# A change to a kernel

A Trainium2 kernel in raw Bass. Each change is traced through the code before it is run; then its result is given, and at the end why.

## The inputs

From the reference program:

~~~python
D_MODEL = 1024
BATCH = 1
SEQ = 512
DEPTH = 2
MLA_HEADS = 4
MLA_Q_RANK = 256
MLA_KV_RANK = 128
MLA_NOPE = 64
MLA_ROPE = 32
MLA_V = 64
MLA_Q_BLOCK = 128
SC_WIDTH = 256
SC_KERNEL = 3
CF_WIDTH = 256
CF_KERNEL = 31
GQ_HEADS = 4
GQ_KV_HEADS = 2
GQ_HEAD_DIM = 64
WINDOW = 128
BLOCK = 128
ROPE_THETA = 10000.0
N_EXPERTS = 16
EXPERT_FF = 1024
EC_CAPACITY_FACTOR = 2
LN_EPS = 1e-5
RMS_EPS = 1e-6
DEEPNORM_ALPHA = (2 * DEPTH) ** 0.25
DEEPNORM_BETA = (8 * DEPTH) ** -0.25
NEG_INF = -1e30
IN_SPLITS = (MLA_Q_RANK, MLA_KV_RANK, MLA_ROPE,
             SC_WIDTH, SC_WIDTH, SC_WIDTH,
             CF_WIDTH, CF_WIDTH,
             GQ_HEADS * GQ_HEAD_DIM, GQ_KV_HEADS * GQ_HEAD_DIM, GQ_KV_HEADS * GQ_HEAD_DIM)
D_IN = sum(IN_SPLITS)
D_MIX = MLA_HEADS * MLA_V + SC_WIDTH + CF_WIDTH + GQ_HEADS * GQ_HEAD_DIM
kernel_name = "hybrid_parallel_mla_conv_swa_ecmoe_encoder"
_drawn_inputs = setup_inputs
def setup_inputs(seed: int = 0) -> dict:
    key = jax.random.key(seed)
    ks = jax.random.split(key, 24)
    L = DEPTH
    x = jax.random.normal(ks[0], (BATCH, SEQ, D_MODEL), jnp.float32)
    offset = jax.random.randint(ks[1], (BATCH, 1), 0, 1024, dtype=jnp.int32)
    positions = (offset + jnp.arange(SEQ, dtype=jnp.int32)[None, :]).astype(jnp.int32)
    return {
        "x": x,
        "positions": positions,
        "w_in": _normal(ks[2], (L, D_MODEL, D_IN), D_MODEL ** -0.5),
        "q_norm_g": 1.0 + _normal(ks[3], (L, MLA_Q_RANK), 0.02),
        "w_uq": _normal(ks[4], (L, MLA_Q_RANK, MLA_HEADS * (MLA_NOPE + MLA_ROPE)), MLA_Q_RANK ** -0.5),
        "kv_norm_g": 1.0 + _normal(ks[5], (L, MLA_KV_RANK), 0.02),
        "w_ukv": _normal(ks[6], (L, MLA_KV_RANK, MLA_HEADS * (MLA_NOPE + MLA_V)), MLA_KV_RANK ** -0.5),
        "sconv_w": _normal(ks[7], (L, SC_KERNEL, SC_WIDTH), SC_KERNEL ** -0.5),
        "cconv_w": _normal(ks[8], (L, CF_KERNEL, CF_WIDTH), CF_KERNEL ** -0.5),
        "cconv_b": _normal(ks[9], (L, CF_WIDTH), 0.02),
        "cnorm_g": 1.0 + _normal(ks[10], (L, CF_WIDTH), 0.02),
        "cnorm_b": _normal(ks[11], (L, CF_WIDTH), 0.02),
        "sink": _normal(ks[12], (L, GQ_HEADS), 0.5),
        "w_out": _normal(ks[13], (L, D_MIX, D_MODEL), DEEPNORM_BETA * D_MIX ** -0.5),
        "ln1_g": 1.0 + _normal(ks[14], (L, D_MODEL), 0.02),
        "ln1_b": _normal(ks[15], (L, D_MODEL), 0.02),
        "w_router": _normal(ks[16], (L, D_MODEL, N_EXPERTS), D_MODEL ** -0.5),
        "b_router": _normal(ks[17], (L, N_EXPERTS), 0.01),
        "w_gate": _normal(ks[18], (L, N_EXPERTS, D_MODEL, EXPERT_FF), D_MODEL ** -0.5),
        "w_up": _normal(ks[19], (L, N_EXPERTS, D_MODEL, EXPERT_FF), D_MODEL ** -0.5),
        "w_down": _normal(ks[20], (L, N_EXPERTS, EXPERT_FF, D_MODEL), DEEPNORM_BETA * EXPERT_FF ** -0.5),
        "ln2_g": 1.0 + _normal(ks[21], (L, D_MODEL), 0.02),
        "ln2_b": _normal(ks[22], (L, D_MODEL), 0.02),
    }
def setup_inputs(seed=0):
    import zlib
    import numpy as np
    out = dict(_drawn_inputs(seed))
    spreads = {}
    factors = {'q_norm_g': 8.0,
     'kv_norm_g': 8.0,
     'cconv_b': 8.0,
     'cnorm_g': 8.0,
     'cnorm_b': 8.0,
     'sink': 29.314,
     'b_router': 8.0}
    for name, (base, spread) in spreads.items():
        noise = np.random.default_rng([zlib.crc32(name.encode()), seed]).standard_normal(out[name].shape)
        drawn = base * np.exp(spread * noise) if base else spread * noise
        out[name] = __import__('jax').numpy.asarray(drawn.astype(out[name].dtype))
    for name, factor in factors.items():
        out[name] = (out[name] * factor).astype(out[name].dtype)
    return out
~~~

## The kernel

This version passes the check below. Parts that the changes do not touch are left out, as marked.

~~~python
from contextlib import ExitStack
import concourse.bass as bass
import numpy as np
from concourse import mybir
F32 = mybir.dt.float32
F32R = mybir.dt.float32r
I32 = mybir.dt.int32
I16 = mybir.dt.int16
U32 = mybir.dt.uint32
ALU = mybir.AluOpType
ACT = mybir.ActivationFunctionType
AX_X = mybir.AxisListType.X
P = 128
DEPTH, D, S = 2, 1024, 512
KD = D // P
NT = S // P
MLA_H, NOPE, ROPE, VD = 4, 64, 32, 64
QK = NOPE + ROPE
Q_RANK, KV_RANK = 256, 128
GQ_H, GQ_D = 4, 64
SC_K, CF_K, CF_W = 3, 31, 256
N_EXP, FF, CAP = 16, 1024, 64
PAIRS = N_EXP // 2
LN_EPS, RMS_EPS = 1e-5, 1e-6
ALPHA = (2 * DEPTH) ** 0.25
MLA_SCALE = float(QK) ** -0.5
GQ_SCALE = float(GQ_D) ** -0.5
CF_G, CF_A, SC_C, SC_H, SC_B, KV, GQK, QLAT, GQQ, GQV, KROPE = 0, 2, 4, 6, 8, 10, 11, 12, 14, 16, 17
N_IN = 18
IN_SLOTS = N_IN // 2
RING = 16
SLOT = 2 * FF
HI_AT = IN_SLOTS
X_HI_AT = HI_AT + 2
WOUT_AT = X_HI_AT + 2
LN1_AT = WOUT_AT + D // P // 2
MOE_AT = LN1_AT + 1
PAIR_CHUNKS = 3 * KD
LN2_AT = MOE_AT + PAIRS * PAIR_CHUNKS
CHUNKS = -(-(LN2_AT + 1) // RING) * RING
BODY_PAIRS = 2
assert BODY_PAIRS * PAIR_CHUNKS % RING == 0
def loads(slot, last):
    return sum(n % RING == slot and not HI_AT <= n < WOUT_AT for n in range(min(last, LN2_AT) + 1))
PAR = {}
_at = 0
for _name, _n in (("sconv", 2 * SC_K), ("cconv", 2 * CF_K), ("cconv_b", 2), ("cnorm_g", 2), ("cnorm_b", 2),
                  ("q_g", 2), ("kv_g", 1), ("sink", GQ_H), ("b_router", N_EXP)):
    PAR[_name] = _at
    _at += _n
N_PAR = _at
IDENT, ONES, ROT_A, ROT_D, BAND, FREQ = 0, P, 2 * P, 3 * P, 4 * P, 4 * P + 3 * P
N_CONST = FREQ + 1
TWO_PI_1 = 6.28125
TWO_PI_2 = float(np.float32(np.floor((2 * np.pi - TWO_PI_1) * 2**20) / 2**20))
TWO_PI_3 = float(np.float32(2 * np.pi - TWO_PI_1 - TWO_PI_2))
ROUND = 1.5 * 2.0**23
PI_BELOW = 3.1415925
TILE_ORDER = (0, 2, 1, 3)
def bank_uses():
    order = []
    for place, t in enumerate(TILE_ORDER):
        for half in range(2):
            order.append((("xT", t, half), 4 + (2 * place + half) % 4))
    for i in range(N_IN):
        order.append((("in", i), i % 4))
        if i == QLAT + 1:
            order += [(("ssq", 0), 4), (("mean",), 6), (("rotD", 0), 7)]
        if i == GQQ + 1:
            order += [(("ssq", 1), 5)]
        if i == GQV:
            order += [(("rotD", 1), 4), (("rotD", 2), 6)]
    order += [(("var",), 7), (("gvT",), 5)]
    order += [(("qup", h), 4 + h) for h in range(MLA_H)]
    order += [(("kup", 0), 4), (("kup", 1), 5), (("vup", 0), 6), (("vup", 1), 7)]
    order += [(("rotQ",), 6), (("rotK",), 2)]
    order += [(("YD", 0), 5), (("YD", 1), 6)]
    for i in range(NT * GQ_H):
        order += [(("SD", i), (0, 1, 4, 7)[i % 4]), (("TD", i), 2 + i % 2)]
    order += [(("YA", 0), 4), (("YA", 1), 7)]
    for i in range(NT * MLA_H):
        order += [(("SA", i), (0, 1, 5, 6)[i % 4]), (("TA", i), 2 + i % 2)]
    for t in range(NT):
        order += [(("mix", t, n), (2 * t + n) % 4) for n in range(2)]
        order += [(("x1T", t, half), 4 + half) for half in range(2)]
    order += [(("logits",), 6), (("affT",), 7), (("slotT",), 6)]
    place, count = {}, [0] * 8
    for name, bank in order:
        place[name] = (bank, count[bank])
        count[bank] += 1
    first = list(count)
    pair = [(("xsT", half), 6 + half) for half in range(2)]
    pair += [(("G", n), n) for n in range(2)] + [(("U", n), 2 + n) for n in range(2)]
    pair += [(("hT", half), 6 + half) for half in range(2)]
    pair += [(("O", n), 4 + n) for n in range(2)]
    pair += [(("Y", t, n), 6 + n) for t in range(NT) for n in range(2)]
    for name, bank in pair:
        place[name] = (bank, count[bank])
        count[bank] += 1
    per_pair = [c - f for c, f in zip(count, first)]
    total = [f + PAIRS * q for f, q in zip(first, per_pair)]
    return place, per_pair, total
USES, PER_PAIR, PER_LAYER = bank_uses()
def trunk(nc, x_in, positions, w_in, w_uq, w_ukv, w_router, params, w_out, ln1, ln2, w_gate, w_up, w_down,
          consts, iota, out):
    x1_rows = nc.dram_tensor("x1_rows", (S, D), F32, kind="Internal").ap()
    with ExitStack() as ctx:
        def sb(name, shape, dt=F32):
            return ctx.enter_context(nc.sbuf_tensor(name, shape, dt))
        def sem(name):
            return ctx.enter_context(nc.semaphore(name))
        with nc.sbuf_tensor("w_lo", [P, IN_SLOTS, SLOT], F32R) as w_lo, \
                nc.sbuf_tensor("w_hi", [P, 2, SLOT], F32R) as w_hi, \
                nc.sbuf_tensor("x_hi", [P, KD, S], F32R) as x_hi:
# ... lines 115 to 119 left out
        par = sb("par", [P, N_PAR])
        wq = sb("wq", [P, 2, MLA_H * QK])
        wkv = sb("wkv", [P, MLA_H * (NOPE + VD)])
        wr = sb("wr", [P, KD, N_EXP])
        X = sb("X", [P, NT, D])
        with nc.sbuf_tensor("x_low", [P, KD, S], F32R) as x_lo:
# ... lines 126 to 136 left out
        def view(flat, at, *shape):
            n = int(np.prod(shape))
            v = flat[:, at:at + n]
            if len(shape) == 2:
                v = v.rearrange("p (a b) -> p a b", b=shape[1])
            return v
# ... lines 143 to 149 left out
        pt_a = view(Xf, 0, 4, S)
        pt_d = view(Xf, 0, GQ_H, 3 * P)
        p_d = view(Xf, 2048, GQ_H, 3 * P)
        p_a = view(Xf, 2048, 4, S)
        tmp_d = view(Xf, 2048, 3, S)
        Qh = view(work, 0, MLA_H, S)
        Kh = view(work, 2048, MLA_H, S)
        mix = view(work, 4096, 8, S)
        YA, YB, YC, YD = 0, 2, 4, 6
        qlat = view(work, 8192, 2, S)
        V = view(work, 8192, NT, MLA_H * VD)
# ... lines 161 to 171 left out
        G = view(work, 10240, S)
# ... lines 173 to 186 left out
        slot_f = stat[:, 160:168]
        slot_gate = stat[:, 168:176]
        c_rms, c_ln = stat[:, 176:177], stat[:, 177:178]
        aff = view(work, 7168 + 384, NT, N_EXP)
        banks = [ctx.enter_context(nc.psum_tensor(f"bank{i}", [P, 512], F32)) for i in range(8)]
        slot_full = [sem(f"slot_full{i}") for i in range(RING)]
        chunk_free = sem("chunk_free")
        bank_full = [sem(f"bank_full{i}") for i in range(8)]
        bank_free = [sem(f"bank_free{i}") for i in range(8)]
        consts_in, x_in_sem, pos_in = sem("consts_in"), sem("x_in_sem"), sem("pos_in")
        params_in = sem("params_in")
        x_hi_ready, w_hi_ready, w_lo0_ready, w_lo_ready = (
            sem(n) for n in ("x_hi_ready", "w_hi_ready", "w_lo0_ready", "w_lo_ready"))
        small_ready = sem("small_ready")
        x_ready, x_stored, x_back = sem("x_ready"), sem("x_stored"), sem("x_back")
        angles_ready, sines_ready, trig_ready = sem("angles_ready"), sem("sines_ready"), sem("trig_ready")
        prod_ready, sconv_ready, yb_ready = sem("prod_ready"), sem("sconv_ready"), sem("yb_ready")
        cconv_ready, cdev_ready, csq_ready = sem("cconv_ready"), sem("cdev_ready"), sem("csq_ready")
        rnorm_ready, lat_ready, z_ready, th_ready, yc_ready = (
            sem(n) for n in ("rnorm_ready", "lat_ready", "z_ready", "th_ready", "yc_ready"))
        rot_d_out, rope_d_ready = sem("rot_d_out"), sem("rope_d_ready")
        cos_a_done, rope_a_ready = sem("cos_a_done"), sem("rope_a_ready")
        dmax_ready, dexp_done, dp_ready, pvd_done = (
            sem(n) for n in ("dmax_ready", "dexp_done", "dp_ready", "pvd_done"))
        amax_ready, ap_ready, pva_done = sem("amax_ready"), sem("ap_ready"), sem("pva_done")
        var_ready, rstd_ready = sem("var_ready"), sem("rstd_ready")
        x1_ready, x1_stored, y_init = sem("x1_ready"), sem("x1_stored"), sem("y_init")
        nmr_ready, centred, gained, biased = (sem(n) for n in ("nmr_ready", "centred", "gained", "biased"))
        lsub_ready, lexp_done, aff_ready, slots_ready, route_ready = (
            sem(n) for n in ("lsub_ready", "lexp_done", "aff_ready", "slots_ready", "route_ready"))
        cur_ready = sem("cur_ready")
        xs_full = [sem(f"xs_full{i}") for i in range(2)]
        g_ready = sem("g_ready")
        dve_step, act_step, pool_step = sem("dve_step"), sem("act_step"), sem("pool_step")
        passed = {e: sem(f"passed_{e}") for e in ("dve", "act", "pool", "pe")}
        def at(lay, per_layer, n):
            return lay * per_layer + n
        def bank_count(name, lay, more, pair):
            bank, nth = USES[name]
            if isinstance(pair, int) and pair == 0:
                return bank, lay * PER_LAYER[bank] + (nth + more)
            return bank, lay * PER_LAYER[bank] + pair * PER_PAIR[bank] + (nth + more)
        def full(eng, name, lay, pair=0):
            bank, n = bank_count(name, lay, 1, pair)
            eng.wait_ge(bank_full[bank], n)
        def read_out(eng, name, lay, pair=0):
            bank, n = bank_count(name, lay, 2, pair)
            eng.wait_ge(bank_free[bank], n)
        def before(eng, name, lay, pair=0):
            bank, n = bank_count(name, lay, 1, pair)
            eng.wait_ge(bank_free[bank], n)
        def B(name):
            return banks[USES[name][0]]
        def fullsem(name):
            return bank_full[USES[name][0]]
        def freesem(name):
            return bank_free[USES[name][0]]
        class Steps:
            def __init__(self, eng, s):
                self.eng, self.sem, self.n = eng, s, 0
            def did(self, ins):
                ins.then_inc(self.sem, 1)
                self.n += 1
            def wait(self):
                self.eng.wait_ge(self.sem, self.n)
            def restart(self):
                self.eng.drain()
                self.eng.sem_clear(self.sem)
                self.n = 0
        block = ctx.enter_context(nc.Block())
        @block.sync
        def _(sp):
            sp.dma_start(cst[:], consts).then_inc(consts_in, 16)
            sp.dma_start(slot_iota[:], iota).then_inc(consts_in, 16)
            with sp.Fori(0, DEPTH) as lay:
                for n in [*range(HI_AT), *range(WOUT_AT, LN1_AT + 1)]:
                    sp.wait_ge(chunk_free, at(lay, CHUNKS, n + 1))
                    slot = n % RING
                    if n < HI_AT:
                        src, dst = w_in[lay, n], ring[:, slot]
                    elif n < LN1_AT:
                        k = 2 * (n - WOUT_AT)
                        src = w_out[lay, k * P:(k + 2) * P].rearrange("(c p) f -> p c f", p=P)
# ... lines 270 to 285 left out
        def slot_in(eng, lay, n, body=0):
            slot = n % RING
            count = lay * (16 * loads(slot, CHUNKS)) + 16 * loads(slot, n)
            if not isinstance(body, int):
                count = count + body * (16 * BODY_PAIRS * PAIR_CHUNKS // RING)
            eng.wait_ge(slot_full[slot], count)
        @block.tensor
        def _(pe):
            mm = nc.tensor.matmul
            def transposed(name, lay, src, n_blocks, pair=0, retire=0):
                before(pe, name, lay, pair)
                for c in range(n_blocks):
                    ins = nc.tensor.transpose(B(name)[:, c * P:(c + 1) * P], src[:, c * P:(c + 1) * P], ident)
                    if c == 0 and retire:
                        ins.then_inc(chunk_free, retire)
                ins.then_inc(fullsem(name), 1)
# ... lines 302 to 308 left out
            with pe.Fori(0, DEPTH) as lay:
# ... lines 310 to 317 left out
                def w_parts(n):
                    return [a.rearrange("p (c f) -> p c f", c=KD) for a in (w_hi[:, n % 2], w_lo[:, n])]
                def project(i, passes, first=True, last=True):
                    n, fc = i // 2, i % 2
                    hi, lo = w_parts(n)
                    for number, (w, x) in enumerate(passes):
                        w, x = (hi, lo)[w], (x_hi, x_lo)[x]
                        for k in range(KD):
                            ins = mm(B(("in", i))[:, :], w[:, k, fc * P:(fc + 1) * P], x[:, k, :],
                                     start=(first and number == 0 and k == 0),
                                     stop=(last and number == len(passes) - 1 and k == KD - 1))
                            if fc == 0 and number == 0 and k == 0 and i > 0:
                                ins.then_inc(chunk_free, 1)
                    return ins
                HI_HI, HI_LO, LO_HI = (0, 0), (0, 1), (1, 0)
# ... lines 333 to 380 left out
                def window(n):
                    return max(n - 1, 0), min(n + 2, NT)
                def d_scores(i):
                    n, h = divmod(i, GQ_H)
                    lo, hi = window(n)
                    rows = slice(64 * (h // 2), 64 * (h // 2) + 64)
                    before(pe, ("SD", i), lay)
                    mm(B(("SD", i))[:, 0:(hi - lo) * P], gq[rows, h % 2, n * P:(n + 1) * P],
                       gk[rows, lo * P:hi * P], start=True, stop=True).then_inc(fullsem(("SD", i)), 1)
                read_out(pe, ("in", GQV), lay)
                transposed(("gvT",), lay, gv_turned, NT)
                pe.wait_ge(params_in, at(lay, 64, 64))
                pe.wait_ge(lat_ready, at(lay, 3, 3))
                for h in range(MLA_H):
                    name = ("qup", h)
                    before(pe, name, lay)
# ... lines 397 to 408 left out
                for j in range(2):
                    name = ("vup", j)
                    before(pe, name, lay)
                    for e in range(2):
                        t = 2 * j + e
                        ins = mm(B(name)[:, e * 256:(e + 1) * 256], kvlat[:, t * P:(t + 1) * P],
                                 wkv[:, MLA_H * NOPE:], start=True, stop=True)
                    ins.then_inc(fullsem(name), 1)
                pe.wait_ge(rope_d_ready, at(lay, 3, 3))
                d_scores(0)
                d_scores(1)
                r = slice(NOPE, QK)
                before(pe, ("rotQ",), lay)
                for h in range(MLA_H):
                    read_out(pe, ("qup", h), lay)
                    pe.sem_inc(passed["pe"], 1)
                    ins = mm(B(("rotQ",))[ROPE * h:ROPE * (h + 1), :], rot_a[r, r], Qh[r, h, :], start=True, stop=True)
                ins.then_inc(fullsem(("rotQ",)), 1)
                read_out(pe, ("in", KROPE), lay)
                before(pe, ("rotK",), lay)
                pe.sem_inc(passed["pe"], 1)
                mm(B(("rotK",))[r, :], rot_a[r, r], Kh[r, 0, :], start=True, stop=True).then_inc(fullsem(("rotK",)), 1)
                def d_values(n, j):
                    lo, hi = window(n)
                    if n == 0:
                        before(pe, ("YD", j), lay)
                    for e in range(2):
                        read_out(pe, ("TD", n * GQ_H + 2 * j + e), lay)
                    for kb in range(hi - lo):
                        for e in range(2):
                            h = 2 * j + e
                            ins = mm(B(("YD", j))[64 * e:64 * e + 64, n * P:(n + 1) * P],
                                     gv[:, lo + kb, 64 * j:64 * j + 64], pt_d[:, h, kb * P:(kb + 1) * P],
                                     start=(kb == 0), stop=(kb == hi - lo - 1))
                    ins.then_inc(pvd_done if n < NT - 1 else fullsem(("YD", j)), 1)
                d_scores(2)
                d_scores(3)
                read_out(pe, ("gvT",), lay)
                def a_scores(i):
                    h, t = 2 * (i // 8) + i % 2, i // 2 % NT
                    before(pe, ("SA", i), lay)
                    mm(B(("SA", i))[:, :], Qh[0:QK, h, t * P:(t + 1) * P], Kh[0:QK, h, :], start=True, stop=True)\
                        .then_inc(fullsem(("SA", i)), 1)
                for i in range(NT * GQ_H):
                    n, h = divmod(i, GQ_H)
                    lo, hi = window(n)
                    pe.wait_ge(dp_ready, at(lay, NT * GQ_H, i + 1))
                    before(pe, ("TD", i), lay)
                    for kb in range(hi - lo):
                        ins = nc.tensor.transpose(B(("TD", i))[:, kb * P:(kb + 1) * P],
                                                  p_d[:, h, kb * P:(kb + 1) * P], ident)
                    ins.then_inc(fullsem(("TD", i)), 1)
                    if i + 4 < NT * GQ_H:
                        d_scores(i + 4)
                    elif i + 4 == NT * GQ_H:
                        pe.wait_ge(rope_a_ready, at(lay, 5, 5))
                        for j in range(MLA_H // 2):
                            read_out(pe, ("kup", j), lay)
                        a_scores(0)
                    elif i + 4 == NT * GQ_H + 1:
                        a_scores(1)
                    if h % 2 == 0 and i > 0:
                        d_values((i - 1) // GQ_H, (i - 1) % GQ_H // 2)
                def a_values(j, t):
                    if t == 0:
                        if j == 0:
                            read_out(pe, ("vup", 0), lay)
                            read_out(pe, ("vup", 1), lay)
                        before(pe, ("YA", j), lay)
                    for e in range(2):
                        read_out(pe, ("TA", 8 * j + 2 * t + e), lay)
                    for k in range(NT):
                        for e in range(2):
                            h = 2 * j + e
                            ins = mm(B(("YA", j))[64 * e:64 * e + 64, t * P:(t + 1) * P],
                                     V[:, k, h * VD:(h + 1) * VD], pt_a[:, (2 * t + e) % 4, k * P:(k + 1) * P],
                                     start=(k == 0), stop=(k == NT - 1))
                    ins.then_inc(pva_done if t < NT - 1 else fullsem(("YA", j)), 1)
                d_values(NT - 1, 1)
                for i in range(NT * MLA_H):
                    pe.wait_ge(ap_ready, at(lay, NT * MLA_H, i + 1))
                    before(pe, ("TA", i), lay)
                    for k in range(NT):
# ... lines 492 to 494 left out
                    for later in ((2, 3, 4) if i == 0 else (i + 4,)):
                        if later < NT * MLA_H:
                            a_scores(later)
                    if i % 2 == 0 and i > 0:
                        a_values((i - 2) // 8, (i - 2) // 2 % NT)
                a_values(1, NT - 1)
                def router(t, retire=0):
                    for half in range(2):
                        pe.wait_ge(x1_ready, at(lay, 2 * NT, 2 * t + half + 1))
                        transposed(("x1T", t, half), lay, X[:, t, half * 512:half * 512 + 512], 4,
                                   retire=retire if half == 1 else 0)
                    for k in range(KD):
                        if k % 4 == 0:
                            read_out(pe, ("x1T", t, k // 4), lay)
                        ins = mm(B(("logits",))[:, t * N_EXP:(t + 1) * N_EXP], x1T[:, k, t * P:(t + 1) * P],
                                 wr[:, k, :], start=(k == 0), stop=(k == KD - 1))
                    return ins
# ... lines 512 to 516 left out
                for t in range(NT):
                    for n in range(2):
                        name = ("mix", t, n)
                        before(pe, name, lay)
                        for k in (4, 5, 2, 3, 6, 7, 0, 1):
                            if t == 0 and n == 0 and k % 2 == 0:
                                slot_in(pe, lay, WOUT_AT + k // 2)
                                if k == 0:
# ... lines 525 to 545 left out
                with pe.Fori(0, PAIRS // BODY_PAIRS) as body:
                    for b in range(BODY_PAIRS):
# ... lines 548 to 554 left out
                        for part, kind in enumerate("GU"):
                            for n in range(2):
                                before(pe, (kind, n), lay, pair)
                            for k in range(KD):
# ... lines 559 to 561 left out
                                for n in range(2):
                                    for e in range(2):
                                        ins = mm(B((kind, n))[64 * e:64 * e + 64, :], xsT[:, k, 64 * e:64 * e + 64],
                                                 w[:, e, n * 512:(n + 1) * 512], start=(k == 0), stop=(k == KD - 1))
                                        if n == 0 and e == 0 and part + k > 0:
                                            ins.then_inc(chunk_free, 1)
                                    if k == KD - 1:
# ... lines 569 to 609 left out
        def _(v):
            step = Steps(v, dve_step)
            did, wait = step.did, step.wait
            def hold(s, n):
                v.wait_ge(s, n)
                v.sem_inc(passed["dve"], 1)
# ... lines 616 to 648 left out
            def half_stats(t, n):
                did(nc.vector.bn_stats(bn[:, t, 6 * n:6 * n + 6], X[:, t, n * 512:(n + 1) * 512]))
            def variance(lay, t, second):
                wait()
                nc.vector.bn_aggr(mv[:, t, :], bn[:, t, :]).then_inc(var_ready, 1)
                v.wait_ge(var_ready, at(lay, 2 * NT, 4 * second + t + 1))
            def layer_norm(lay, t, gains, second, done):
# ... lines 656 to 661 left out
                for n in range(2):
                    cols = slice(n * 512, (n + 1) * 512)
                    v.wait_ge(dve_step, step.n - 1 + n)
                    nc.vector.scalar_tensor_tensor(out=X[:, t, cols], in0=X[:, t, cols], scalar=rstd[:, t:t + 1],
                                                   in1=gains[:, D + n * 512:D + (n + 1) * 512],
                                                   op0=ALU.mult, op1=ALU.add).then_inc(done, 1)
            with v.Fori(0, DEPTH) as lay:
                step.restart()
# ... lines 670 to 704 left out
                with v.Fori(1, CF_K) as tap:
                    for j in range(2):
                        v.wait_ge(dve_step, tap * 2 + (start - 3 + j))
                        nc.vector.scalar_tensor_tensor(
                            out=mix[:, YC + j], in0=u[:, j, bass.ds(tap, S)],
                            scalar=par[:, bass.ds(tap + (PAR["cconv"] + j * CF_K), 1)],
                            in1=mix[:, YC + j], op0=ALU.mult, op1=ALU.add).then_inc(dve_step, 1)
                step.n += 2 * (CF_K - 1)
                wait()
                for j in range(2):
                    c = PAR["cconv_b"] + j
                    nc.vector.tensor_scalar(mix[:, YC + j], mix[:, YC + j], 0.5, par[:, c:c + 1], ALU.mult, ALU.add)\
                        .then_inc(cconv_ready, 1)
                did(nc.vector.tensor_scalar(halfgb, par[:, PAR["cnorm_g"]:PAR["cnorm_g"] + 4], 0.5, None, ALU.mult))
                hold(prod_ready, at(lay, 2, 2))
                for k in range(SC_K):
                    for j in range(2):
# ... lines 722 to 724 left out
                        else:
                            v.wait_ge(dve_step, step.n - 1 if (j == 0 or k < SC_K - 1) else step.n)
                            ins = nc.vector.scalar_tensor_tensor(
                                out=scc[:, j], in0=prod[:, j, k:k + S], scalar=par[:, c:c + 1],
                                in1=scc[:, j], op0=ALU.mult, op1=ALU.add)
                            if k < SC_K - 1:
                                did(ins)
                            else:
                                ins.then_inc(sconv_ready, 1)
                for j in range(2):
# ... lines 735 to 737 left out
                    nc.vector.scalar_tensor_tensor(
                        out=mix[:, YC + j], in0=B(("mean",))[:, :], scalar=-1.0 / CF_W, in1=mix[:, YC + j],
                        op0=ALU.mult, op1=ALU.add).then_inc(freesem(("mean",)) if j else cdev_ready, 1)
                v.wait_ge(rnorm_ready, at(lay, 3, 1))
                nc.vector.scalar_tensor_tensor(out=kvlat, in0=kvlat, scalar=par[:, PAR["kv_g"]:PAR["kv_g"] + 1],
# ... lines 743 to 761 left out
                for j in range(2):
                    nc.vector.tensor_scalar(mix[:, YC + j], mix[:, YC + j], halfgb[:, j:j + 1], halfgb[:, 2 + j:3 + j],
                                            ALU.mult, ALU.add).then_inc(z_ready, 1)
                v.wait_ge(th_ready, at(lay, 2, 2))
                for j in range(2):
                    nc.vector.scalar_tensor_tensor(out=mix[:, YC + j], in0=csq[:, j], scalar=1.0, in1=mix[:, YC + j],
                                                   op0=ALU.add, op1=ALU.mult).then_inc(yc_ready, 1)
                def d_width(n):
                    return (0 if n > 0 else P), ((min(n + 2, NT) - max(n - 1, 0)) * P)
                def d_max(i):
                    n, h = divmod(i, GQ_H)
                    off, w = d_width(n)
                    if i >= GQ_H:
                        full(v, ("TD", i - GQ_H), lay)
                        v.sem_inc(passed["dve"], 1)
                    full(v, ("SD", i), lay)
                    v.sem_inc(passed["dve"], 1)
                    ins = nc.vector.tensor_tensor_reduce(p_d[:, h, 0:w], B(("SD", i))[:, 0:w], band[:, off:off + w],
                                                         1.0, -3.0e38, ALU.add, ALU.max, mx[:, i:i + 1])
                    ins.then_inc(freesem(("SD", i)), 1)
                    read_out(v, ("SD", i), lay)
                    c = PAR["sink"] + h
                    nc.vector.tensor_scalar(nmx[:, i:i + 1], mx[:, i:i + 1], par[:, c:c + 1], -1.0,
                                            ALU.max, ALU.mult).then_inc(dmax_ready, 1)
                def d_norm(i):
                    n, h = divmod(i, GQ_H)
                    off, w = d_width(n)
                    v.wait_ge(dexp_done, at(lay, NT * GQ_H, i + 1))
                    did(nc.vector.tensor_tensor(rs[:, i:i + 1], rs[:, i:i + 1], snk[:, i:i + 1], ALU.add))
                    wait()
                    did(nc.vector.reciprocal(rinv[:, i:i + 1], rs[:, i:i + 1]))
                    wait()
                    nc.vector.tensor_scalar(p_d[:, h, 0:w], p_d[:, h, 0:w], rinv[:, i:i + 1], None, ALU.mult)\
                        .then_inc(dp_ready, 1)
                hold(rope_d_ready, at(lay, 3, 3))
                def a_max(i):
                    full(v, ("SA", i), lay)
                    v.sem_inc(passed["dve"], 1)
                    nc.vector.tensor_reduce(nmx[:, i:i + 1], B(("SA", i))[:, :], AX_X, ALU.max, negate=True)\
                        .then_inc(amax_ready, 1)
                def a_norm(i):
                    read_out(v, ("SA", i), lay)
                    did(nc.vector.reciprocal(rinv[:, i:i + 1], rs[:, i:i + 1]))
                    wait()
                    nc.vector.tensor_scalar(p_a[:, i % 4], p_a[:, i % 4], rinv[:, i:i + 1], None, ALU.mult)\
                        .then_inc(ap_ready, 1)
                r = slice(NOPE, QK)
                def k_rope():
                    tmp = mix[r, YA]
                    hold(cos_a_done, at(lay, 3, 1))
                    full(v, ("rotK",), lay)
                    nc.vector.tensor_tensor(tmp, B(("rotK",))[r, :], sin_a[r, :], ALU.mult)\
                        .then_inc(freesem(("rotK",)), 1)
                    read_out(v, ("rotK",), lay)
                    for h in (1, 2, 3, 0):
                        ins = nc.vector.tensor_tensor(Kh[r, h, :], Kh[r, 0, :], tmp, ALU.add)
                    ins.then_inc(rope_a_ready, 1)
                def q_rope(h):
                    tmp = mix[r, YA + (h + 1) % 2]
                    if h % 2 == 0:
                        hold(cos_a_done, at(lay, 3, 2 + h // 2))
                    own = slice(ROPE * h, ROPE * (h + 1))
                    full(v, ("rotQ",), lay)
                    v.sem_inc(passed["dve"], 1)
                    ins = nc.vector.tensor_tensor(tmp, B(("rotQ",))[own, :], sin_a[own, :], ALU.mult)
                    if h < MLA_H - 1:
                        did(ins)
                        wait()
                    else:
                        ins.then_inc(freesem(("rotQ",)), 1)
                        read_out(v, ("rotQ",), lay)
                    nc.vector.tensor_tensor(Qh[r, h, :], Qh[r, h, :], tmp, ALU.add).then_inc(rope_a_ready, 1)
                d_max(0)
                d_max(1)
                for i in range(NT * GQ_H):
                    if i + 2 < NT * GQ_H:
                        d_max(i + 2)
                    else:
                        a_max(i + 2 - NT * GQ_H)
                    d_norm(i)
                    if i == 0:
                        k_rope()
                    elif i <= MLA_H:
                        q_rope(i - 1)
                a_norm(0)
                for j in range(2):
                    full(v, ("YD", j), lay)
                    nc.vector.tensor_copy(mix[:, YD + j], B(("YD", j))[:, :]).then_inc(freesem(("YD", j)), 1)
                a_max(2)
                for i in range(1, NT * MLA_H):
                    if i + 2 < NT * MLA_H:
                        a_max(i + 2)
                    a_norm(i)
                for j in range(2):
                    full(v, ("YA", j), lay)
                    nc.vector.tensor_copy(mix[:, YA + j], B(("YA", j))[:, :]).then_inc(freesem(("YA", j)), 1)
                ln1_gb = ring[:, LN1_AT % RING]
                hold(x_back, at(lay, 16, 16))
                slot_in(v, lay, LN1_AT)
                v.sem_inc(passed["dve"], 1)
                for t in range(NT):
                    for n in range(2):
                        name = ("mix", t, n)
                        full(v, name, lay)
                        cols = slice(n * 512, (n + 1) * 512)
                        nc.vector.scalar_tensor_tensor(out=X[:, t, cols], in0=X[:, t, cols], scalar=ALPHA,
                                                       in1=B(name)[:, :], op0=ALU.mult, op1=ALU.add)\
                            .then_inc(freesem(name), 1)
                        read_out(v, name, lay)
# ... lines 871 to 878 left out
                br = par[:, PAR["b_router"]:PAR["b_router"] + N_EXP].unsqueeze(1).broadcast_to([P, NT, N_EXP])
                nc.vector.tensor_tensor(lg, lgp, br, ALU.add).then_inc(freesem(("logits",)), 1)
                read_out(v, ("logits",), lay)
                v.sem_inc(passed["dve"], 1)
# ... lines 883 to 886 left out
                hold(lexp_done, at(lay, 1, 1))
                did(nc.vector.tensor_reduce(lsum, lg, AX_X, ALU.add))
                wait()
                did(nc.vector.reciprocal(lsum, lsum))
# ... lines 891 to 927 left out
                def expert_pair(pair, last=False):
# ... lines 929 to 940 left out
                    for t in range(NT):
                        for n in range(2):
                            name = ("Y", t, n)
                            cols = slice(n * 512, (n + 1) * 512)
                            full(v, name, lay, pair)
                            nc.vector.tensor_tensor(X[:, t, cols], X[:, t, cols], B(name)[:, :], ALU.add)\
                                .then_inc(freesem(name), 1)
                            if last:
# ... lines 949 to 959 left out
                    if last:
                        hold(gained, at(lay, 2, 2))
                        nc.vector.tensor_tensor(X[:, 1], X[:, 1], ln2_gb[:, D:2 * D], ALU.add).then_inc(x_ready, 2)
                        layer_norm(lay, NT - 1, ln2_gb, 1, x_ready)
                with v.Fori(0, PAIRS // BODY_PAIRS - 1) as body:
# ... lines 965 to 969 left out
        def _(ac):
# ... lines 971 to 983 left out
            with ac.Fori(0, DEPTH) as lay:
                step.restart()
                nc.scalar.preload_act_table_set("exp_and_others")
                def arrived(i):
                    if i % 2 == 1 and 3 <= i < 2 * IN_SLOTS - 3:
                        w_high((i + 3) // 2)
                def w_high(n):
                    if n >= 2:
                        full(ac, ("in", 2 * n - 3), lay)
                    slot_in(ac, lay, n)
                    act(w_hi[:, n % 2], ring[:, n], ACT.Copy).then_inc(w_hi_ready, 1)
# ... lines 995 to 1007 left out
                def copy_out(name, dst, src=None, scale=1.0, frees=True):
                    if name[0] == "in":
                        arrived(name[1])
                    full(ac, name, lay)
                    ins = act(dst, B(name)[:, :] if src is None else src, ACT.Copy, scale=scale)
                    if frees:
                        ins.then_inc(freesem(name), 1)
                    return ins
# ... lines 1016 to 1036 left out
                def inverse_root(name, dst, n, eps):
                    full(ac, name, lay)
                    act(dst, B(name)[:, :], ACT.Ln, scale=1.0 / n, bias=eps).then_inc(freesem(name), 1)
                    read_out(ac, name, lay)
                    act(dst, dst, ACT.Exp, scale=-0.5).then_inc(rnorm_ready, 1)
# ... lines 1042 to 1064 left out
                def d_exp(i):
                    n, h = divmod(i, GQ_H)
                    w = (min(n + 2, NT) - max(n - 1, 0)) * P
                    ac.wait_ge(dmax_ready, at(lay, NT * GQ_H, i + 1))
                    did(act(p_d[:, h, 0:w], p_d[:, h, 0:w], ACT.Exp, bias=nmx[:, i:i + 1], accum_out=rs[:, i:i + 1]))
                    c = PAR["sink"] + h
                    wait()
                    act(snk[:, i:i + 1], par[:, c:c + 1], ACT.Exp, bias=nmx[:, i:i + 1]).then_inc(dexp_done, 1)
                def d_turned(i):
                    n, h = divmod(i, GQ_H)
                    w = (min(n + 2, NT) - max(n - 1, 0)) * P
                    if i == 0:
                        ac.wait_ge(yc_ready, at(lay, 2, 2))
                        ac.wait_ge(yb_ready, at(lay, 2, 2))
                    if n > 0:
                        ac.wait_ge(pvd_done, at(lay, 2 * (NT - 1), 2 * (n - 1) + h // 2 + 1))
                    full(ac, ("TD", i), lay)
                    act(pt_d[:, h, 0:w], B(("TD", i))[:, 0:w], ACT.Copy).then_inc(freesem(("TD", i)), 1)
                def a_exp(i):
                    if i < 3:
                        full(ac, ("TD", NT * GQ_H - 3 + i), lay)
                    elif i > 3:
                        full(ac, ("TA", i - 4), lay)
                    ac.wait_ge(amax_ready, at(lay, NT * MLA_H, i + 1))
                    act(p_a[:, i % 4], B(("SA", i))[:, :], ACT.Exp, bias=nmx[:, i:i + 1],
                        accum_out=rs[:, i:i + 1]).then_inc(freesem(("SA", i)), 1)
                def a_turned(i):
                    if i == 0:
                        full(ac, ("YD", 0), lay)
                        full(ac, ("YD", 1), lay)
                    if i >= 4:
                        j, t = (i - 4) // 8, (i - 4) // 2 % NT
                        if t < NT - 1:
                            ac.wait_ge(pva_done, at(lay, 2 * (NT - 1), (NT - 1) * j + t + 1))
                        else:
                            full(ac, ("YA", j), lay)
                    full(ac, ("TA", i), lay)
                    act(pt_a[:, i % 4], B(("TA", i))[:, :], ACT.Copy).then_inc(freesem(("TA", i)), 1)
                d_exp(0)
                d_exp(1)
                for i in range(NT * GQ_H):
                    if i + 2 < NT * GQ_H:
                        d_exp(i + 2)
                    else:
                        a_exp(i + 2 - NT * GQ_H)
                    d_turned(i)
                a_turned(0)
                a_exp(2)
                for i in range(1, NT * MLA_H):
                    if i + 2 < NT * MLA_H:
                        a_exp(i + 2)
                    a_turned(i)
                full(ac, ("YA", 1), lay)
                ac.dma_start(X[:], out.rearrange("(t p) f -> p t f", p=P)).then_inc(x_back, 16)
                def x1_turned(t):
                    ac.wait_ge(x1_ready, at(lay, 2 * NT, 2 * t + 2))
                    ac.dma_start(x1_rows[t * P:(t + 1) * P], X[:, t]).then_inc(x1_stored, 16)
                    for half in range(2):
                        name = ("x1T", t, half)
                        full(ac, name, lay)
                        act(x1T[:, 4 * half:4 * half + 4, t * P:(t + 1) * P],
                            B(name)[:, :].rearrange("p (c f) -> p c f", c=4), ACT.Copy).then_inc(freesem(name), 1)
# ... lines 1127 to 1137 left out
                        def quarter_copies(kind, dst):
                            for half in range(2):
                                full(ac, (kind, half), lay, pair)
                                act(dst[:, 4 * half:4 * half + 4, :].rearrange("p c f -> p (c f)"),
                                    B((kind, half))[:, :], ACT.Copy).then_inc(freesem((kind, half)), 1)
# ... lines 1143 to 1155 left out
            ac.wait_ge(x1_stored, 16 * NT * DEPTH)
        @block.gpsimd
        def _(g):
            step = Steps(g, pool_step)
            did, wait = step.did, step.wait
            tt = nc.gpsimd.tensor_tensor
            def hold(s, n):
                g.wait_ge(s, n)
                g.sem_inc(passed["pool"], 1)
# ... lines 1165 to 1169 left out
            def mean_part(lay, t):
                hold(rstd_ready, at(lay, 2 * NT, NT + t + 1))
                nc.gpsimd.tensor_scalar(nmr[:, t:t + 1], mv[:, t, 0:1], rstd[:, t:t + 1], -1.0, ALU.mult, ALU.mult)\
                    .then_inc(nmr_ready, 1)
            def inverse_deviation(lay, t, second):
                hold(var_ready, at(lay, 2 * NT, 4 * second + t + 1))
                did(nc.gpsimd.tensor_scalar(rstd[:, t:t + 1], mv[:, t, 1:2], LN_EPS, None, ALU.add))
                wait()
                tt(rstd[:, t:t + 1], rstd[:, t:t + 1], half_neg, ALU.pow).then_inc(rstd_ready, 1)
            with g.Fori(0, DEPTH) as lay:
                step.restart()
                def w_low(n):
                    hold(w_hi_ready, at(lay, IN_SLOTS, n + 1))
                    tt(w_lo[:, n], ring[:, n], w_hi[:, n % 2].bitcast(F32), ALU.subtract)\
                        .then_inc(w_lo_ready, 1)
# ... lines 1185 to 1188 left out
                    hold(freesem(("in", SC_H + j)), bank_count(("in", SC_H + j), lay, 2, 0)[1])
                    tt(prod[:, j, 1:1 + S], prod[:, j, 1:1 + S], scc[:, j], ALU.mult).then_inc(prod_ready, 1)
                for n in range(6, IN_SLOTS):
                    w_low(n)
                hold(sconv_ready, at(lay, 2, 2))
                for j in range(2):
                    hold(freesem(("in", SC_B + j)), bank_count(("in", SC_B + j), lay, 2, 0)[1])
                    tt(mix[:, YB + j], mix[:, YB + j], scc[:, j], ALU.mult).then_inc(yb_ready, 1)
                for j, buf in enumerate((gk, gq[:, 0], gq[:, 1])):
                    hold(freesem(("rotD", j)), bank_count(("rotD", j), lay, 2, 0)[1])
                    did(tt(buf, buf, cos_d[:], ALU.mult))
                    wait()
                    tt(buf, buf, tmp_d[:, j], ALU.add).then_inc(rope_d_ready, 1)
                r = slice(NOPE, QK)
                hold(rope_d_ready, at(lay, 3, 3))
                hold(fullsem(("rotK",)), bank_count(("rotK",), lay, 1, 0)[1])
                tt(Kh[r, 0, :], Kh[r, 0, :], cos_a[r, :], ALU.mult).then_inc(cos_a_done, 1)
                hold(fullsem(("rotQ",)), bank_count(("rotQ",), lay, 1, 0)[1])
                for h in range(0, MLA_H, 2):
                    tt(Qh[r, h:h + 2, :], Qh[r, h:h + 2, :], cos_a[r, :].unsqueeze(1).broadcast_to([ROPE, 2, S]),
                       ALU.mult).then_inc(cos_a_done, 1)
                hold(cos_a_done, at(lay, 3, 3))
                for t in range(NT):
                    inverse_deviation(lay, t, 0)
                hold(route_ready, at(lay, 1, 1))
                hold(x1_stored, at(lay, 16 * NT, 16 * NT))
                def gather(b, pair, count):
                    nc.gpsimd.tensor_copy(cur[:, b:b + 1], slot_i[:, bass.ds(pair, 1)]).then_inc(cur_ready, 1)
                    hold(cur_ready, count)
                    nc.gpsimd.indirect_dma_start(xs[:, b, :], None, x1_rows,
                                                 bass.IndirectOffsetOnAxis(ap=cur[:, b:b + 1], axis=0))\
                        .then_inc(xs_full[b], 16)
                for b in range(BODY_PAIRS):
                    gather(b, b, at(lay, PAIRS, b + 1))
                with g.Fori(1, PAIRS // BODY_PAIRS) as body:
                    for b in range(BODY_PAIRS):
                        bank, nth = USES[("xsT", 1)]
                        hold(bank_full[bank], lay * PER_LAYER[bank] + body * (BODY_PAIRS * PER_PAIR[bank])
                             + ((b - BODY_PAIRS) * PER_PAIR[bank] + nth + 1))
                        gather(b, body * BODY_PAIRS + b, lay * PAIRS + body * BODY_PAIRS + (b + 1))
                ln2_gb = ring[:, LN2_AT % RING]
                slot_in(g, lay, LN2_AT)
                g.sem_inc(passed["pool"], 1)
# ... lines 1232 to 1237 left out
                hold(gained, at(lay, 2, 1))
                tt(X[:, 0], X[:, 0], ln2_gb[:, D:2 * D], ALU.add).then_inc(biased, 1)
                inverse_deviation(lay, 2, 1)
                hold(centred, at(lay, 2, 2))
# ... lines 1242 to 1252 left out
    for at, block in ((ROT_A, ROPE), (ROT_D, GQ_D)):
# ... lines 1254 to 1263 left out
def lay_out(a):
    sizes = (256, 128, 32, 256, 256, 256, 256, 256, 256, 128, 128)
    ends = np.cumsum(sizes)
    q_lat, kv, k_rope, sc_b, sc_c, sc_h, cf_a, cf_g, gq_q, gq_k, gq_v = (
        np.arange(e - n, e) for e, n in zip(ends, sizes))
    gq_q = gq_q.reshape(GQ_H, GQ_D)[[0, 2, 1, 3]].ravel()
    order = np.concatenate([cf_g, cf_a, sc_c, sc_h, sc_b, kv, gq_k, q_lat, gq_q, gq_v])
    w_in = np.zeros((DEPTH, D, IN_SLOTS * 256), np.float32)
    w_in[:, :, :len(order)] = a["w_in"][:, :, order]
    w_in[:, :, len(order) + NOPE:len(order) + QK] = a["w_in"][:, :, k_rope]
    w_in = w_in.reshape(DEPTH, KD, P, IN_SLOTS, 256).transpose(0, 3, 2, 1, 4).reshape(DEPTH, IN_SLOTS, P, SLOT)
    ukv = a["w_ukv"].reshape(DEPTH, KV_RANK, MLA_H, 2, 64).transpose(0, 1, 3, 2, 4).reshape(DEPTH, KV_RANK, -1)
    def on_partitions(v):
        n = v.shape[-1] // P
        return v.reshape(DEPTH, -1, n, P).transpose(0, 3, 2, 1).reshape(DEPTH, P, -1)
    def every(v):
        return np.broadcast_to(v[:, None, :], (DEPTH, P, v.shape[-1]))
# ... lines 1281 to 1290 left out
def kernel(**inputs):
    import concourse.bacc as bacc
    from concourse.bass_utils import run_bass_kernel_spmd
    nc = bacc.Bacc("TRN2", target_bir_lowering=False, num_devices=1)
    arrays = {k: np.ascontiguousarray(v) for k, v in lay_out({k: np.asarray(v) for k, v in inputs.items()}).items()}
    aps = {k: nc.dram_tensor(k, v.shape, mybir.dt.from_np(v.dtype), kind="ExternalInput").ap()
           for k, v in arrays.items()}
    out = nc.dram_tensor("out", (S, D), F32, kind="ExternalOutput").ap()
    trunk(nc, **aps, out=out)
    r = run_bass_kernel_spmd(nc, [arrays], core_ids=[0])
    return r.results[0]["out"].reshape(1, S, D)
~~~

## The check

Each version is built for the chip and then run in the instruction-level simulator with its race detector on. The run must end, and the outputs must be finite and agree with the reference within bounds. A version can fail by a data race, a semaphore race, a deadlock, NaN or inf, wrong values, a read of memory that it has not written, or a refusal by the build. The simulator fills memory that was never written with NaN and refuses most reads of bytes that still belong to an earlier tile.

## Change 1, to the kernel above

~~~diff
--- before.py
+++ after.py
@@ -73,10 +73,10 @@
     order += [(("var",), 7), (("gvT",), 5)]
     order += [(("qup", h), 4 + h) for h in range(MLA_H)]
     order += [(("kup", 0), 4), (("kup", 1), 5), (("vup", 0), 6), (("vup", 1), 7)]
-    order += [(("rotQ",), 6), (("rotK",), 2)]
+    order += [(("rotQ",), 7), (("rotK",), 6)]
     order += [(("YD", 0), 5), (("YD", 1), 6)]
     for i in range(NT * GQ_H):
-        order += [(("SD", i), (0, 1, 4, 7)[i % 4]), (("TD", i), 2 + i % 2)]
+        order += [(("SD", i), (0, 1, 4)[i % 3]), (("TD", i), 2 + i % 2)]
     order += [(("YA", 0), 4), (("YA", 1), 7)]
     for i in range(NT * MLA_H):
         order += [(("SA", i), (0, 1, 5, 6)[i % 4]), (("TA", i), 2 + i % 2)]
@@ -205,7 +205,7 @@
         rnorm_ready, lat_ready, z_ready, th_ready, yc_ready = (
             sem(n) for n in ("rnorm_ready", "lat_ready", "z_ready", "th_ready", "yc_ready"))
         rot_d_out, rope_d_ready = sem("rot_d_out"), sem("rope_d_ready")
-        cos_a_done, rope_a_ready = sem("cos_a_done"), sem("rope_a_ready")
+        cos_a_done, rope_k_ready, rope_a_ready = sem("cos_a_done"), sem("rope_k_ready"), sem("rope_a_ready")
         dmax_ready, dexp_done, dp_ready, pvd_done = (
             sem(n) for n in ("dmax_ready", "dexp_done", "dp_ready", "pvd_done"))
         amax_ready, ap_ready, pva_done = sem("amax_ready"), sem("ap_ready"), sem("pva_done")
@@ -442,7 +442,6 @@
                                      start=(kb == 0), stop=(kb == hi - lo - 1))
                     ins.then_inc(pvd_done if n < NT - 1 else fullsem(("YD", j)), 1)
                 d_scores(2)
-                d_scores(3)
                 read_out(pe, ("gvT",), lay)
                 def a_scores(i):
                     h, t = 2 * (i // 8) + i % 2, i // 2 % NT
@@ -458,14 +457,14 @@
                         ins = nc.tensor.transpose(B(("TD", i))[:, kb * P:(kb + 1) * P],
                                                   p_d[:, h, kb * P:(kb + 1) * P], ident)
                     ins.then_inc(fullsem(("TD", i)), 1)
-                    if i + 4 < NT * GQ_H:
-                        d_scores(i + 4)
-                    elif i + 4 == NT * GQ_H:
+                    if i + 3 < NT * GQ_H:
+                        d_scores(i + 3)
+                    if i + 4 == NT * GQ_H:
                         pe.wait_ge(rope_a_ready, at(lay, 5, 5))
                         for j in range(MLA_H // 2):
                             read_out(pe, ("kup", j), lay)
                         a_scores(0)
-                    elif i + 4 == NT * GQ_H + 1:
+                    if i + 4 == NT * GQ_H + 1:
                         a_scores(1)
                     if h % 2 == 0 and i > 0:
                         d_values((i - 1) // GQ_H, (i - 1) % GQ_H // 2)
@@ -813,9 +812,7 @@
                     nc.vector.tensor_tensor(tmp, B(("rotK",))[r, :], sin_a[r, :], ALU.mult)\
                         .then_inc(freesem(("rotK",)), 1)
                     read_out(v, ("rotK",), lay)
-                    for h in (1, 2, 3, 0):
-                        ins = nc.vector.tensor_tensor(Kh[r, h, :], Kh[r, 0, :], tmp, ALU.add)
-                    ins.then_inc(rope_a_ready, 1)
+                    nc.vector.tensor_tensor(Kh[r, 0, :], Kh[r, 0, :], tmp, ALU.add).then_inc(rope_k_ready, 1)
                 def q_rope(h):
                     tmp = mix[r, YA + (h + 1) % 2]
                     if h % 2 == 0:
@@ -839,10 +836,10 @@
                     else:
                         a_max(i + 2 - NT * GQ_H)
                     d_norm(i)
-                    if i == 0:
+                    if i == 1:
                         k_rope()
-                    elif i <= MLA_H:
-                        q_rope(i - 1)
+                    elif i % 2 == 1 and i <= 2 * MLA_H + 1:
+                        q_rope(i // 2 - 1)
                 a_norm(0)
                 for j in range(2):
                     full(v, ("YD", j), lay)
@@ -1207,7 +1204,11 @@
                 for h in range(0, MLA_H, 2):
                     tt(Qh[r, h:h + 2, :], Qh[r, h:h + 2, :], cos_a[r, :].unsqueeze(1).broadcast_to([ROPE, 2, S]),
                        ALU.mult).then_inc(cos_a_done, 1)
-                hold(cos_a_done, at(lay, 3, 3))
+                hold(rope_k_ready, at(lay, 1, 1))
+                for h in range(1, MLA_H):
+                    ins = nc.gpsimd.tensor_copy(Kh[r, h, :], Kh[r, 0, :])
+                ins.then_inc(rope_a_ready, 1)
+                hold(rope_a_ready, at(lay, 5, 1))
                 for t in range(NT):
                     inverse_deviation(lay, t, 0)
                 hold(route_ready, at(lay, 1, 1))
~~~

### Trace

**Step 1, the diff in order.**
- `bank_uses`: `rotQ` bank 6 to 7, `rotK` bank 2 to 6, and `SD` from `(0, 1, 4, 7)[i % 4]` to `(0, 1, 4)[i % 3]`.
- New semaphore `rope_k_ready`.
- PE prologue: `d_scores(3)` removed.
- PE loop: `d_scores(i + 3)` replaces `i + 4`; `a_scores(0)` stays at i=12 and `a_scores(1)` at i=13, as separate `if`s.
- `k_rope`: four adds into `Kh[r, h]` become one into `Kh[r, 0]`, signalling `rope_k_ready`.
- DVE loop: `k_rope` at i=1, `q_rope` at odd i up to 9.
- Pool: `hold(cos_a_done, 3)` goes. In its place come `hold(rope_k_ready, 1)`, three copies into `Kh[r, 1..3]`, one increment of `rope_a_ready`, and `hold(rope_a_ready, at(lay, 5, 1))`.

**Step 2, does issue order match the use order of each bank?**
- Bank 0: SD0, 3, 6, 9, 12, 15, then SA0.
- Bank 1: SD1, 4, 7, 10, 13, then SA1.
- Bank 4: kup0, SD2, 5, 8, 11, 14, then YA0.
- Bank 6: vup0, rotK, YD1, SA3.
- Bank 7: vup1, rotQ, YA1.

PE issues SD0, SD1, rotQ, rotK, SD2, then SD3 at i=0 and SD15 at i=12. Each passes `before`, whose count comes from the same table. Order and counts agree. The evacuation of `vup` and `kup` is left out, so its place before `d_exp(0)` cannot be confirmed here.

**Step 3, can the shorter score lead deadlock?**
- First trips: DVE runs `d_max(0)`, `d_max(1)`, then at i=0 `d_max(2)` (SD2 is issued in the prologue) and `d_norm(0)`, giving `dp_ready`=1. PE then transposes TD0 and issues SD3 once SD0 is freed. DVE at i=1 finds SD3.
- Middle, i=6: `d_max(8)` needs SD8, issued at PE i=5, which needs `dp_ready` 6 from `d_norm(5)`. That precedes it.
- Last: PE i=12 issues SD15, waits for `rope_a_ready`, then `before(SA0)` waits for SD15's release by `d_max(15)` at DVE i=13. That needs TD11, already issued, and `d_norm(12)`, which needs `d_exp(12)`. ACT does `d_exp(12)` at its i=10.
- `a_max(0)` at DVE i=14 follows. At PE i=12, `d_values(2, 1)` needs TD11 copied; ACT i=11 does `d_exp(13)` first, supplied by `d_max(13)` at DVE i=11.

No cycle.

**Step 4, are the rope steps early enough?** `i // 2 - 1` gives 0, 1, 2, 3 at i = 3, 5, 7, 9. All four q increments precede DVE i=12. YD1 now needs `rotK` freed: `d_values(0, 1)` is at PE i=4, and `k_rope` frees the bank at DVE i=1, ahead of `d_norm(2)`. YD0's bank 5 is untouched. No wait is circular.

**Step 5, can a wait on bank 6 or 7 be met by a later use?** Pool holds `bank_full[6]` at rotK's count. The next increment is YD1's, which needs `rotK` released, and `k_rope` releases it only after `hold(cos_a_done, 1)`, which Pool signals after its hold. For `rotQ` in bank 7, the next increment is YA1's, far behind `rope_a_ready` 5. Both are ordered. PE's row tile 64 writing partitions 64 to 95 of bank 6 is alone in that bank until the release.

**Step 6, are the copies legal and fed?** `Kh` is F32 in SBUF, partitions 64 to 95, so GpSimd may read and write it. `Kh[r, 0]` is written by Pool's cosine product, then by DVE's add after `cos_a_done`. Pool copies after `hold(rope_k_ready, at(lay, 1, 1))`. DVE increments this once per layer, so layer 1 waits for 2, and that increment itself needs layer 1's Pool product.

The three copies share source and write distinct `h`. Only the last signals. By the Trainium skill's GPSIMD Engine Reference each core works through its own share in order and completion needs all eight cores, so the last copy's completion covers the earlier two. No copy reads another core's partitions.

**Step 7, scratch reuse.** `k_rope` uses `mix[r, YA]`, `q_rope(0)` uses `YA + 1`, and `q_rope(1)` uses `YA` at i=5, after `k_rope`'s add at i=1 on the same DVE queue with waited steps between. The sequence of uses is as before, only further apart. The new in-place add reads what `read_out(v, ("rotK",), lay)` made complete.

**Step 8, what did the removed `hold(cos_a_done, 3)` protect?** It made Pool wait for its own Qh products. DVE still waits at 2 and 3 before using them, and the Pool instructions that follow touch `stat`. No data access is exposed.

**Step 9, who increments `rope_a_ready`?** Before the change only DVE did, five times. Now Pool does once (`ins.then_inc(rope_a_ready, 1)` after the copies) and DVE four times, in `q_rope`. PE waits for `at(lay, 5, 5)`: all five are needed, so their mutual order does not matter there.

**Step 10, what meets Pool's `hold(rope_a_ready, at(lay, 5, 1))`?** In layer 0 the value is 1. Is DVE's first q increment ordered after Pool's wait or after the copies? `q_rope(0)` waits for `cos_a_done` 2 and `rotQ` full, both available before the copies. The first q increment comes at DVE i=3, after `k_rope` signalled `rope_k_ready` at i=1, and nothing in between waits for Pool. So two possibilities stand:
- Pool's copies finish first and the wait is met by Pool's own increment.
- DVE's `q_rope(0)` increments first and the wait passes with the third copy still running.

Whichever occurs in time, no edge excludes the other. In layer 1 the value is 6 over a base of 5, with the same two candidates. The later q increments are equally unordered with the wait, as `passed["pool"]` is not awaited by DVE in any printed line.

**Step 11, does that early pass also spoil data?** Following Pool work uses `stat`, and PE still needs all five increments before reading `Kh`. Values would remain right, and no data race or wrong values come first.

**Step 12, weighing.** Banks, counts, progress and data order hold on the printed lines. The fault left is structural: a wait for one of five increments on a semaphore raised by two unordered engines. The ambiguity exists on every schedule, and a detector that tracks which increments can satisfy a wait should report it in layer 0. The uncertainty is whether it judges by ordering or by the observed timing. The forecast is a semaphore race at Pool's wait on `rope_a_ready`.

Verdict before the run: it fails with a semaphore race (chance of passing: 14 in 100).

### Result

The version failed with a semaphore race.

~~~text
SemaphoreRace: DVE (I-2791) increments semaphore 163:rope_a_ready from 1 to 2 and is not ordered after Pool (I-4533)'s wait for it >= 1, which can be met by Pool (I-4527) (incremented it to 1) and also by this update: on hardware the wait may pass after either.
~~~

## Trying a fix

Step 10 found it: Pool's `hold(rope_a_ready, at(lay, 5, 1))` counts one increment, which Pool's I-4527 can supply. DVE's I-2791, 1 to 2, follows neither that wait nor the copies. Counting all five, as PE does, leaves no increment of the layer uncounted.

~~~diff
--- before.py
+++ after.py
@@ -1209,5 +1209,5 @@
                     ins = nc.gpsimd.tensor_copy(Kh[r, h, :], Kh[r, 0, :])
                 ins.then_inc(rope_a_ready, 1)
-                hold(rope_a_ready, at(lay, 5, 1))
+                hold(rope_a_ready, at(lay, 5, 5))
                 for t in range(NT):
                     inverse_deviation(lay, t, 0)
~~~

The wait now needs Pool's one increment and DVE's four. The next ones belong to layer 1: Pool's follows the wait in its own queue, and DVE's follow `cos_a_done`, which Pool raises after the wait. Every `q_rope` needs only the cosine products, already issued before the wait, so no cycle arises; Pool's next work awaits `var_ready`, later still. The remaining risk is a second fault in left-out lines, such as an alias of `Kh`. Chance of passing: 88 in 100.

The patched version passed the check.

The run confirms that a wait for all five increments removes the reported race; it was not run on a chip. The patch cures the fault. Pool now also waits for four query adds, but all rope changes stay and its next work waits for `var_ready` anyway. "Every `q_rope` needs only the cosine products" is false: `full(v, ("rotQ",), lay)` needs PE as well. The alias risk was a guess at left-out lines.

## Why change 1 failed

By the race detector's rule, an increment that a wait for at least a count did not count is safe when it is ordered after the wait, or after the increments that were counted. A `q_rope` increment had neither order against Pool's wait for one.

Before the change DVE alone raised this semaphore, and PE's wait for five needed every increment of the layer. Pool's wait was on `cos_a_done`, raised by Pool itself.

By the printed code PE would still read finished `Kh` and `Qh` on a chip, and an early pass on Pool exposes no printed access. Likely only the checker objects; not run.

The trace in hindsight. Step 10 decided it: it names both candidates for Pool's wait in layer 0. Its words "nothing in between waits for Pool" are false: `q_rope(0)` holds `cos_a_done` at 2, raised by Pool's first `Qh` product. That product precedes the copies, so the finding stands.

Step 8's claim, repeated in step 11, that following Pool work touches `stat` is too broad: the gathers into `xs` and the adds into `X` follow too, behind further holds. That `inverse_deviation` works in `stat`, and step 6's F32 `Kh`, rest on left-out definitions. Step 2 left the early evacuations open; the patched version keeps those lines and passes.

The result settles step 12's doubt: Pool's increment came first in time, yet the race was reported, so order is judged rather than observed timing. Step 9, and what step 11 says of PE, hold: PE's wait for all five was unambiguous throughout.

To carry over. When a change adds a second engine's increment to a counting semaphore, check every wait on it: each increment able to meet it must be required by the wait's value, or ordered after the wait or after the increments that it counts, even if the final total is unambiguous.
